# A change to a kernel

A Trainium2 kernel in Tile. Each change is traced through the code before it is run; then its result is given, and at the end why.

## The inputs

From the reference program:

~~~python
D_MODEL = 1024
BATCH = 1
SEQ = 512
DEPTH = 2
CTX_LEN = 256
GRID_W = 64
ROPE_THETA = 10000.0
NORM_EPS = 1e-6
QBLOCK = 128
HEAD_DIM = 64
GROUP_W = D_MODEL // 4
MIX_W = 4 * GROUP_W
A_HEADS = GROUP_W // HEAD_DIM
A_KV_HEADS = A_HEADS // 2
SSM_HEAD_DIM = 64
SSM_HEADS = GROUP_W // SSM_HEAD_DIM
SSM_STATE = 128
SSM_GROUPS = 2
SSM_CONV = 3
SSM_CHUNK = 64
SSM_CONV_CH = GROUP_W + 2 * SSM_GROUPS * SSM_STATE
C_HEADS = GROUP_W // HEAD_DIM
C_KV_HEADS = C_HEADS // 2
WINDOW = 128
MLA_HEADS = 4
MLA_V_DIM = GROUP_W // MLA_HEADS
MLA_NOPE = 64
MLA_ROPE = 32
MLA_Q_RANK = 192
MLA_KV_RANK = 128
D_FF = 2816
FFN_CONV = 3
A_COLS = (A_HEADS + 2 * A_KV_HEADS) * HEAD_DIM
B_COLS = GROUP_W + SSM_CONV_CH + 2 * SSM_HEADS
C_COLS = (C_HEADS + 2 * C_KV_HEADS) * HEAD_DIM
D_COLS = MLA_Q_RANK + MLA_KV_RANK + MLA_ROPE
IN_COLS = A_COLS + B_COLS + C_COLS + D_COLS
IN_SPLITS = [A_COLS, A_COLS + B_COLS, A_COLS + B_COLS + C_COLS]
~~~

The reference program's inputs, by name, type and shape:

~~~text
x: float32 [1, 512, 1024]
c: float32 [1, 1024]
ctx: float32 [1, 256, 1024]
c_ctx: float32 [1024]
norm1_w: float32 [2, 1024]
w_mod: float32 [2, 1024, 6144]
b_mod: float32 [2, 6144]
w_in: float32 [2, 1024, 2408]
attn_q_norm: float32 [2, 64]
attn_k_norm: float32 [2, 64]
ssm_conv_w: float32 [2, 768, 3]
ssm_conv_b: float32 [2, 768]
ssm_dt_bias: float32 [2, 2, 4]
ssm_a_log: float32 [2, 2, 4]
ssm_d: float32 [2, 4]
ssm_norm_w: float32 [2, 256]
win_sink: float32 [2, 4]
mla_q_norm: float32 [2, 192]
mla_w_uq: float32 [2, 192, 384]
mla_kv_norm: float32 [2, 128]
mla_w_ukv: float32 [2, 128, 512]
w_out: float32 [2, 1024, 1024]
norm2_w: float32 [2, 1024]
ffn_w_up: float32 [2, 1024, 5632]
ffn_conv_w: float32 [2, 2816, 3]
ffn_conv_b: float32 [2, 2816]
ffn_w_down: float32 [2, 2816, 1024]
final_norm_w: float32 [1024]
~~~

## The kernel

This version passes the check below. Parts that the changes do not touch are left out, as marked.

~~~python
from contextlib import ExitStack
import numpy as np
import concourse.bass as bass
import concourse.tile as tile
from concourse import mybir
from concourse._compat import with_exitstack
F32 = mybir.dt.float32
F32R = mybir.dt.float32r
BF16 = mybir.dt.bfloat16
I32 = mybir.dt.int32
AF = mybir.ActivationFunctionType
ALU = mybir.AluOpType
AX = mybir.AxisListType
D = 1024
SEQ = 512
CTX = 256
TOK = SEQ + CTX
DEPTH = 2
KD = D // 128
D_FF = 2816
NJ = D_FF // 128
HD = 64
GRID_W = 64
THETA = 10000.0
EPS = 1e-6
NEG = -1e30
QS = HD ** -0.5
DS = 96 ** -0.5
GROUPS = (2, 4, 6, 8, 10, 12, 14, 16, 19)
LOOK = 3
AHEAD = 10
NA, NC, NS = 0, 0, 12
WY = 4
WA, WC, WM, WD = 0.3, 0.3, 1.0, 1.0
N_S3 = 41
N_W4 = 16
N_TINY = 27
SD = (1, 3)
STEP = 256
NP1 = 8
WP = 0.3
WQ, DQ = 0, 0
V0, V1, HC = 3, 0, 12
TK = 2
POOLK = (1, 3, 5, 7)
UPS = [(j, i) for j in range(NJ) for i in (1, 0)]
LASTM = 4
HA, HB = 0, 2
H2 = [(slice(0, 256), 0), (slice(256, SEQ), 0)]
LAT = slice(0, SEQ)
CT = slice(SEQ, TOK)
SEG = [LAT, CT]
SEGW = [SEQ, CTX]
LC = [(LAT, 0), (CT, 1)]
PARTS = [
    ("n1", 8), ("n2", 8), ("bmod", 48), ("qn", 1), ("kn", 1), ("scw", 18), ("scb", 6), ("snw", 2),
    ("sd", 2), ("mqn", 2), ("mkn", 1), ("fcw", 66), ("fcb", 22), ("sink", 4), ("dtb", 8), ("alog", 8),
]
POFF = {}
_o = 0
for _n, _w in PARTS:
    POFF[_n] = (_o, _w)
    _o += _w
NPAR = _o
CONSTS = [("ident", 128), ("ones", 128), ("sel", 2), ("fnw", 8), ("cosA", 512), ("sinA", 512), ("cosM", 512),
          ("sinM", 512), ("uf", 128), ("ub", 128), ("bones", 128)]
N_CON0 = 266
COFF = {}
_o = 0
for _n, _w in CONSTS:
    COFF[_n] = (_o, _w)
    _o += _w
NCON = _o
SWAP16 = [(i + 16) % 32 for i in range(32)]
SWAP8 = [(i // 16) * 16 + (i + 8) % 16 for i in range(32)]
T_AQ, T_AK, T_CQ, T_CK, T_Z, T_X, T_B, T_C, T_DQ, T_DX, T_DKV = 0, 2, 3, 5, 6, 8, 10, 12, 14, 15, 16
NT_IN = 17
@with_exitstack
def trunk(ctx: ExitStack, tc: tile.TileContext, a, out):
    nc = tc.nc
    pe, act, dve, pool = nc.tensor, nc.scalar, nc.vector, nc.gpsimd
    P1 = ctx.enter_context(tc.tile_pool(name="keep", bufs=1))
    PW = ctx.enter_context(tc.tile_pool(name="work", bufs=2))
    PX = ctx.enter_context(tc.tile_pool(name="spill", bufs=1, space=bass.MemoryType.DRAM))
    xd = PX.tile([128, KD, TOK], F32, name="xd")
    PS = ctx.enter_context(tc.tile_pool(name="ps", bufs=2, space=bass.MemoryType.PSUM))
    def b2(name):
        return PS.tile([128, 1024], F32, tag="b2", name=name, bufs=2)
    def b1(name):
        return PS.tile([128, 512], F32, tag="b1", name=name, bufs=4)
    def acc(name, segs):
        return [b1(name)[:, 0:SEGW[s]] for s in segs]
    def acc2(name, segs):
        t = b2(name)
        return [t[:, SEG[s]] for s in segs]
    def s3(name, dt=F32, shape=(TOK,)):
        n = int(np.prod(shape))
        t = PW.tile([128, TOK], dt, tag="s3", name=name, bufs=N_S3)[:, :n]
        if len(shape) == 2:
            t = t.rearrange("p (a b) -> p a b", b=shape[1])
        elif len(shape) == 3:
            t = t.rearrange("p (a b c) -> p a b c", b=shape[1], c=shape[2])
        return t
    def w4(name, shape=(1024,), dt=F32R):
        n = int(np.prod(shape))
        t = PW.tile([128, 1024], dt, tag="w4", name=name, bufs=N_W4)[:, :n]
        if len(shape) == 2:
            t = t.rearrange("p (a b) -> p a b", b=shape[1])
        elif len(shape) == 3:
            t = t.rearrange("p (a b c) -> p a b c", b=shape[1], c=shape[2])
        return t
    def tiny(name, w=48):
        return PW.tile([128, 48], F32, tag="tiny", name=name, bufs=N_TINY)[:, :w]
    def mm(out, lhsT, rhs, start, stop, **kw):
        pe.matmul(out, lhsT, rhs, start=start, stop=stop, **kw)
    def split(hi, lo, src):
        act.copy(hi, src)
        dve.tensor_tensor(lo, src, hi.bitcast(F32), op=ALU.subtract)
    def psplit(hi, lo, src):
        act.copy(hi, src)
        pool.tensor_tensor(lo, src, hi.bitcast(F32), op=ALU.subtract)
    def run(*streams):
        live = [[g, w, 0.0] for g, w in streams]
        while live:
            s = min(live, key=lambda e: e[2])
            try:
                next(s[0])
                s[2] += 1.0 / s[1]
            except StopIteration:
                live.remove(s)
    def waits(n):
        for _ in range(n):
            yield
    def chain(*gens):
        for g in gens:
            yield from g
    x = []
    def get_x(src, sl=slice(0, TOK), new=True):
        if new:
            x[:] = [s3(f"x{m}") for m in range(KD)]
        for m in range(KD):
            nc.sync.dma_start(x[m][:, sl], src[:, m, sl])
    cT = P1.tile([128, KD, 2], F32, tag="cT", name="cT")
    con = P1.tile([128, NCON], F32, tag="con", name="con")
    par = [P1.tile([128, NPAR], F32, tag=f"par{l}", name=f"par{l}") for l in range(DEPTH)]
    cb = P1.tile([128, 3, 128], BF16, tag="cb", name="cb")
# ... lines 147 to 149 left out
    def C(n):
        o, w = COFF[n]
        return con[:, o:o + w]
    def par_at(l, n, i=0, w=1):
        o, _ = POFF[n]
        return par[l][:, o + i:o + i + w]
    ident, ones, bones = C("ident"), C("ones"), C("bones")
    cact = P1.tile([128, KD, 32], F32, tag="cact", name="cact")
    dve.memset(cact, 0.0)
    act.activation(cact[:, :, 0:2], cT, AF.Silu)
    mod = [P1.tile([128, 2, 48], F32, tag=f"mod{l}", name=f"mod{l}") for l in range(DEPTH)]
    def mod_chunks(l, chs):
        for ch in chs:
            ps = b1("psm")
            for c in range(2):
                for q in range(2):
                    wm = w4("wm", (4, 256), F32)
                    nc.sync.dma_start(wm, a["wmod"][l, 2 * ch + c, q])
                    for g in range(4):
                        mm(ps[32 * g:32 * g + 32, 256 * c:256 * c + 256], cact[:, 4 * q + g, :], wm[:, g, :], q == 0, q == 1,
                           tile_position=(0, 32 * g))
                yield
            row = s3("mrow", F32, (512,))
            act.copy(row, ps)
            for i in range(4):
                mm(ps[:, 2 * i:2 * i + 2], row[:, 128 * i:128 * i + 128], C("sel"), True, True)
            dve.tensor_tensor(
                mod[l][:, :, 4 * ch:4 * ch + 4], ps[:, 0:8].rearrange("p (i t) -> p t i", t=2),
                par_at(l, "bmod", 4 * ch, 4).unsqueeze(1).to_broadcast([128, 2, 4]), op=ALU.add)
            yield
    def mod_pool(l, chs):
        for hc in [2 * ch + c for ch in chs for c in range(2)]:
# ... lines 182 to 194 left out
            for t in range(2):
                for i in range(2):
                    mm(ps[:, 2 * t + i:2 * t + i + 1], accs[:, t, 128 * i:128 * i + 128], ones[:, 0:1], True, True)
            dve.tensor_tensor(
                mod[l][:, :, 2 * hc:2 * hc + 2], ps[:, 0:4].rearrange("p (t i) -> p t i", i=2),
                par_at(l, "bmod", 2 * hc, 2).unsqueeze(1).to_broadcast([128, 2, 2]), op=ALU.add)
            yield
    def load_w(src, n=KD * 128):
        raw = w4("raw", (1024,), F32)[:, :n]
        nc.sync.dma_start(raw, src)
        hl = (w4("whi")[:, :n], w4("wlo")[:, :n])
        split(*hl, raw)
        return hl
    def rstd_steps(ps, n, w, y):
        v, t = tiny("nv", w), tiny("nt", w)
        dve.tensor_scalar(v, ps[:, :w], 1.0 / n, EPS, op0=ALU.mult, op1=ALU.add)
        yield
        dve.tensor_scalar(t.bitcast(I32), v.bitcast(I32), 1, None, op0=ALU.logical_shift_right)
        yield
        dve.tensor_scalar(y.bitcast(I32), t.bitcast(I32), -1.0, float(0x5F3759DF), op0=ALU.mult, op1=ALU.add)
# ... lines 215 to 222 left out
    def rstd_cols(ps, n, w):
        y = tiny("ny", w)
        for _ in rstd_steps(ps, n, w, y):
            pass
        return y
    def bcast(cols, segs, tiles, heads=1):
        for s, ps in zip(segs, tiles):
            for i in range(SEGW[s] // 128):
                for e in range(heads):
                    j = (SEG[s].start // 128 + i) * heads + e
                    n = 128 // heads
                    src, dst = cols[:, j:j + 1].to_broadcast([128, n]), ps[n * e:n * e + n, 128 * i:128 * i + 128]
                    if heads == 1:
                        pe.transpose(dst, src, ident)
                    else:
                        mm(dst, src, ident, True, True, tile_position=(0, n * e))
        return tiles
    def tok_sums(ps, sqs, segs, rhs, w=1):
        for s in segs:
            for j in range(SEG[s].start // 128, SEG[s].stop // 128):
                for i, (sq, r) in enumerate(sqs):
                    mm(ps[:, w * j:w * j + w], sq[:r, 128 * j:128 * j + 128], rhs[:r, :], i == 0, i == len(sqs) - 1)
    class Norm:
        def __init__(self, parts, mods=None, srcs=()):
            self.parts, self.mods, self.srcs, self.ps, self.hls = parts, mods, srcs, None, None
            self.sq, self.hi, self.lo, self.t, self.gens = {}, [], [], {}, []
        def prefetch(self):
            self.hls = [load_w(src) for src in self.srcs]
        def start(self, i, wait=0):
            self.gens.append(self.stats(i, wait))
        def tick(self, n=1):
            for _ in range(n):
                if self.gens and next(self.gens[0], self) is self:
                    self.gens.pop(0)
        def drain(self):
            while self.gens:
                self.tick()
        def square(self, m, sl, eng):
            n = m if m in (0, 7) else 9
            if n == 9:
                sq = s3("sq")
            else:
                if n not in self.sq:
                    self.sq[n] = s3(f"sq{n}")
                sq = self.sq[n]
            act.activation(sq[:, sl], x[m][:, sl], AF.Square)
            if n == 9:
                eng.tensor_tensor(self.sq[0][:, sl], self.sq[0][:, sl], sq[:, sl], op=ALU.add)
        def stats(self, i, wait):
            for _ in range(wait):
                yield
            if self.ps is None:
                self.ps = b2("psnr")
            sl = self.parts[i][0]
# ... lines 277 to 282 left out
            y = tiny("ny", j1 - j0)
            yield from rstd_steps(ps, D, j1 - j0, y)
            for j in range(j0, j1):
                pe.transpose(self.ps[:, 128 * j:128 * j + 128], y[:, j - j0:j - j0 + 1].to_broadcast([128, 128]), ident)
            yield
        def scales(self, half):
            l, wname, isc, _ = self.mods
            if half == 0:
                self.sct = tiny("msc", 16).rearrange("p (s k) -> p s k", k=8)
            b = 4 * half
            dve.scalar_tensor_tensor(self.sct[:, :, b:b + 4], mod[l][:, :, isc * 8 + b:isc * 8 + b + 4], 1.0,
                                     par_at(l, wname, b, 4).unsqueeze(1).to_broadcast([128, 2, 4]),
                                     op0=ALU.add, op1=ALU.mult)
        def first(self, i, k):
            sl, s = self.parts[i]
            if i == 0 and k % 4 == 0:
                self.scales(k // 4)
            t = s3("ht")[:, :sl.stop - sl.start]
            dve.scalar_tensor_tensor(t, x[k][:, sl], self.sct[:, s, k:k + 1], self.ps[:, sl], op0=ALU.mult, op1=ALU.mult)
            self.t[i, k] = t
        def step(self, i, k):
# ... lines 304 to 319 left out
            else:
                act.activation(hi, t, AF.Identity, bias=sh)
                dve.scalar_tensor_tensor(lo, t, sh, hi.bitcast(F32), op0=ALU.add, op1=ALU.subtract)
    def first_item(norm, tiles, halfway=None):
        def load():
            if norm.hls is None:
                norm.prefetch()
            return norm.hls
# ... lines 328 to 372 left out
        return load, begin, 4
    def gemm(items):
        posts = []
        def step():
            for g in list(posts):
                if next(g, posts) is posts:
                    posts.remove(g)
        w = items[0][0]()
        for i, (_, begin, *late) in enumerate(items):
            late = late[0] if late else 0
            quanta, post = begin(w)
            for q, _ in enumerate(quanta):
                if q == late and i + 1 < len(items):
                    w = items[i + 1][0]()
                step()
                yield
            if next(post, posts) is not posts:
                posts.append(post)
        while posts:
            step()
            yield
# ... lines 394 to 407 left out
    def mixers(l, norm, halfway, mods):
# ... lines 409 to 412 left out
        QW = TOK if wc else SEQ
        def in_tile(t, segs, post, mw=128):
            def begin(hl):
                take, rest = post()
                return dense(take, hl, h, segs, mw, STEP), rest
            return (lambda: load_w(a["win"][l, t]), begin)
        def rope(dst, src, cos, sin, mask, rows=slice(0, 128)):
            sh = s3("rsh")
            dve.stream_shuffle(sh[rows, LAT], src[rows, LAT], mask)
            dve.tensor_tensor(dst[rows, LAT], src[rows, LAT], cos[rows], op=ALU.mult)
            pool.tensor_tensor(sh[rows, LAT], sh[rows, LAT], sin[rows], op=ALU.mult)
            dve.tensor_tensor(dst[rows, LAT], dst[rows, LAT], sh[rows, LAT], op=ALU.add)
        class Half:
            def __init__(self, prep, score, todo, vhl, yf, hh, tok0, sink, ctxq):
                self.__dict__.update(locals())
        def scores(hf, qi):
            hf.prep()
            ps = b2("pss")
            if hf.ctxq:
# ... lines 432 to 434 left out
                nm, sm, p = tiny("nm", 2), tiny("sm", 2), s3("p", F32, (2, CTX))
                dve.tensor_reduce(nm, v, axis=AX.X, op=ALU.max, negate=True)
                n, t0 = 2, 0
            else:
                width, t0 = hf.score(ps, qi)
                v = ps[:, :width].unsqueeze(1)
                nm, sm, p = tiny("nm", 1), tiny("sm", 1), s3("p", F32, (1, TOK))[:, :, :width]
                dve.tensor_reduce(nm, ps[:, :width], axis=AX.X, op=ALU.max, negate=True)
                n = width // 128
            w = 2 if hf.ctxq else 1
            sink = hf.sink()
            if sink is not None:
                dve.tensor_scalar(nm, nm, sink[1], None, op0=ALU.min)
            for i in range(w):
                act.activation(p[:, i], v[:, i], AF.Exp, bias=nm[:, i:i + 1], accum_out=sm[:, i:i + 1])
            if sink is not None:
                e = tiny("esk", 2)[:, :w]
                act.activation(e, nm, AF.Exp, bias=sink[0])
                dve.tensor_tensor(sm, sm, e, op=ALU.add)
            dve.reciprocal(sm, sm)
# ... lines 455 to 474 left out
                pt = b1("pspt")
                for j in range(j0, j1):
                    pe.transpose(pt[:, 128 * (j - j0):128 * (j - j0) + 128], p[:, 0, 128 * (j - t0):128 * (j - t0) + 128],
                                 ident)
                hi, lo = [hf.pa[i][:, j0:j1, qsl] if j0 < 4 else hf.pb[:, i, 0:j1 - 4, qsl] for i in range(2)]
                split(hi, lo, pt[:, 0:128 * (j1 - j0)].rearrange("p (j q) -> p j q", q=128))
        def values(hf):
            yp = b1("psy")
            vhl = hf.vhl()
            def pr(i, kt, c0, c1):
                if hf.ctxq:
                    return hf.pb[:, i, kt, c0:c1]
                return hf.pa[i][:, kt, c0:c1] if kt < 4 else hf.pb[:, i, kt - 4, c0:c1]
            for i, (kt, vj, c0, c1) in enumerate(hf.todo):
                last = i == len(hf.todo) - 1
                if not last:
                    mm(yp[:, c0:c1], vhl[:, vj, :], pr(0, kt, c0, c1), i == 0, False)
                mm(yp[0:64, c0:c1], vhl[:, vj, 0:64], pr(1, kt, c0, c1), False, False)
                if last:
                    mm(yp[:, c0:c1], vhl[:, vj, :], pr(0, kt, c0, c1), False, True)
            t = PW.tile([64, 256], F32, tag="yt", name="yt", bufs=1)
            act.copy(t, yp[64:128, 0:256])
            dve.tensor_tensor(hf.yf()[64 * hf.hh:64 * hf.hh + 64, hf.tok0:hf.tok0 + 256], yp[0:64, 0:256], t, op=ALU.add)
        def attention(halves):
            units = []
            for hf in halves:
                units += [(hf, 0)] if hf.ctxq else [(hf, 0), (hf, 1)]
            got = {}
            n = len(units)
            for i in range(n + LOOK + 1):
                for j in range(i, min(n, i + AHEAD + 1)):
                    units[j][0].prep()
                if i < n:
                    got[i] = scores(*units[i])
                j = i - LOOK - 1
                if j >= 0 and (j + 1 == n or units[j + 1][1] == 0):
                    values(units[j][0])
                j = i - LOOK
                if 0 <= j < n:
                    turn(*units[j], got.pop(j))
                yield
        ALL6 = [(j, j, 0, 256) for j in range(6)]
        CTX2 = [(0, 4, 0, 256), (1, 5, 0, 256)]
        def once(f):
            box = []
            def g():
                if not box:
                    box.append(f())
                return box[0]
            return g
        def gqa(q, k, vt, sinkp, banded, ys):
            kmap = [(0, 256, 0), (512, 256, 256), (256, 256, 512)] if banded else [(0, TOK, 0)]
            cpos = 256 if banded else 512
            pos = (0, 1, 4, 5)
            halves = []
            for kv in range(2):
                r0 = slice(64 * kv, 64 * kv + 64)
                def get_kv(r0=r0, kv=kv):
                    kh, kl = s3("kh", F32R), s3("kl", F32R)
                    for s0, n, d0 in kmap:
                        for r in (slice(0, 64), slice(64, 128)):
                            act.copy(kh[r, d0:d0 + n], k[r0, s0:s0 + n])
                        for r in (slice(0, 64), slice(64, 128)):
                            pool.tensor_tensor(kl[r, d0:d0 + n], k[r0, s0:s0 + n], kh[r0, d0:d0 + n].bitcast(F32),
                                              op=ALU.subtract)
                    vhl = s3("vhl", F32R, (6, 128))
                    psplit(vhl[:, :, 0:64], vhl[:, :, 64:128], vt[:, :, 64 * kv:64 * kv + 64])
                    ys.append(s3("yf"))
                    return kh, kl, vhl, ys[-1]
                get_kv = once(get_kv)
                for hh in range(2):
                    hd = 2 * kv + hh
                    rh = slice(64 * hh, 64 * hh + 64)
                    rl = slice(64 - 64 * hh, 128 - 64 * hh)
                    def get_q(kv=kv, rh=rh, rl=rl):
                        qh = s3("qh", F32R)
                        act.copy(qh[rh, :QW], q[kv][rh, :QW])
                        pool.tensor_tensor(qh[rl, :QW], q[kv][rh, :QW], qh[rh, :QW].bitcast(F32), op=ALU.subtract)
                        return qh
                    get_q = once(get_q)
                    def prep(get_kv=get_kv, get_q=get_q):
                        get_kv()
                        get_q()
                    def sink(hd=hd):
                        return None if sinkp is None else (sinkp[0][:, hd:hd + 1], sinkp[1][:, hd:hd + 1])
                    def sc_mm(ps, q0, c0, w, masks=(), get_kv=get_kv, get_q=get_q):
                        kh, kl = get_kv()[:2]
                        qh = get_q()
                        qs = slice(q0, q0 + 128)
                        for o in range(0, w, 512):
                            n = min(512, w - o)
                            mm(ps[:, o:o + n], qh[:, qs], kh[:, c0 + o:c0 + o + n], True, False)
                            ms = [m for m in masks if o <= m[1] < o + n]
                            mm(ps[:, o:o + n], qh[:, qs], kl[:, c0 + o:c0 + o + n], False, not ms)
                            for i, (mi, mo) in enumerate(ms):
                                mm(ps[:, mo:mo + 128], cb[:, 0, :], cb[:, mi, :], False, i == len(ms) - 1)
                    def vhl(get_kv=get_kv):
                        return get_kv()[2]
                    def yf(get_kv=get_kv):
                        return get_kv()[3]
                    for hb in range(2):
                        def score(ps, qi, hb=hb, sc_mm=sc_mm):
                            i = 2 * hb + qi
                            if not banded:
                                sc_mm(ps, 128 * i, 0, TOK)
                                return TOK, 0
                            t0, t1 = ((0, 4), (0, 5), (1, 6), (2, 6))[i]
                            masks = []
                            if i > 0:
                                masks.append((1, (pos[i - 1] - t0) * 128))
                            if i < 3:
                                masks.append((2, (pos[i + 1] - t0) * 128))
                            sc_mm(ps, 128 * i, 128 * t0, 128 * (t1 - t0), masks)
                            return 128 * (t1 - t0), t0
                        if banded:
                            todo = [(2, 4, 0, 256)]
                            for j in range(4):
                                qb = [b for b in range(2) if abs(2 * hb + b - j) <= 1]
                                if qb:
                                    todo.append((pos[j], j, 128 * qb[0], 128 * qb[-1] + 128))
                            todo.append((3, 5, 0, 256))
                        else:
                            todo = ALL6
                        halves.append(Half(prep, score, todo, vhl, yf, hh, 256 * hb, sink, False))
                    if wc:
                        def score(ps, qi, sc_mm=sc_mm):
                            sc_mm(ps, 512 + 128 * qi, cpos, CTX)
                        halves.append(Half(prep, score, CTX2, vhl, yf, hh, SEQ, sink, True))
            return attention(halves)
        qn = tiny("qn", 1)
        dve.tensor_scalar(qn, par_at(l, "qn"), QS, None, op0=ALU.mult)
        def a_post(dst, w, segs):
            def post():
                sq, qw = s3("sq"), s3("qw")
                def take(s, p):
                    act.activation(sq[:, SEG[s]], p, AF.Square)
                    act.activation(qw[:, SEG[s]], p, AF.Copy, scale=w)
                return take, rest(sq, qw)
            def rest(sq, qw):
                pn = b1("psn")
                tok_sums(pn, [(sq, 128)], segs, bones[:, 0:128:64], 2)
                y = rstd_cols(pn, HD, 12 if len(segs) > 1 else 8)
                rope(dst, qw, C("cosA"), C("sinA"), SWAP16)
                yield
                yield
                rs = bcast(y, segs, acc2("psr", segs), 2)
                dve.tensor_tensor(dst[:, LAT], dst[:, LAT], rs[0], op=ALU.mult)
                if len(segs) > 1:
                    dve.tensor_tensor(dst[:, CT], qw[:, CT], rs[1], op=ALU.mult)
                yield
            return post
        aq, ak = [s3("aq0"), s3("aq1")], s3("ak")
        cq, ck = [], []
        vta, vtc = [], []
        dtr = tiny("dtr", 48).rearrange("p (c e) -> p c e", e=8)
        a_tiles = [(qsegs, a_post(aq[i], qn, qsegs)) for i in range(2)]
        a_tiles.append((both, a_post(ak, par_at(l, "kn"), both)))
        a_items = [first_item(norm, a_tiles, halfway)]
        def v_item(j, box=[]):
            def load():
                if j == 0:
                    vta.append(s3("vta", F32, (6, 128)))
                    vtc.append(s3("vtc", F32, (6, 128)))
                    box[:] = [(k0, k1, load_w(a["wv"][l][:, 264 * k0:264 * k1], (k1 - k0) * 264))
                              for k0, k1 in ((0, 3), (3, 6), (6, 8))]
            def begin(_):
                pv = b1("psv")
                sl = slice(128 * j, 128 * j + 128)
                def quanta():
                    for k0, k1, hl in box:
                        for k in range(k0, k1):
                            wsl = slice((k - k0) * 264, (k - k0) * 264 + 264)
                            for jj, (hh, wi) in enumerate(((h[0], 0), (h[1], 0), (h[0], 1))):
                                mm(pv[:, 0:264], hh[k][:, sl], hl[wi][:, wsl], k == 0 and jj == 0,
                                   k == KD - 1 and jj == 2)
                        yield
                def post():
                    act.copy(vta[0][:, j, :], pv[:, 0:128])
                    act.copy(vtc[0][:, j, :], pv[:, 128:256])
                    dve.tensor_copy(dtr[:, j, :], pv[:, 256:264])
                    yield
                return quanta(), post()
            return load, begin
        v_items = [v_item(j) for j in range(6)]
        def c_post(sc, segs, box):
            def post():
                dst = s3("cqk")
                box.append(dst)
                qw = s3("qw", F32, (SEQ,))
                def take(s, p):
                    act.activation(dst[:, CT] if s else qw, p, AF.Copy, scale=sc)
                return take, rest(dst, qw)
            def rest(dst, qw):
                rope(dst, qw, C("cosA"), C("sinA"), SWAP16)
                yield
            return post
        c_items = [in_tile(T_CQ + i, qsegs, c_post(QS, qsegs, cq)) for i in range(2)]
        c_items.append(in_tile(T_CK, both, c_post(1.0, both, ck)))
        dq, dkv, d_low = [], [], []
        def d_post(box, segs, r, then=None):
            def post():
                box.append(s3("dlow"))
                t = box[-1]
                def take(s, p):
                    act.copy(t[0:r, SEG[s]], p[0:r])
                return take, then() if then else iter(())
            return post
        def norm_split(srcs, n, segs, res):
            W = TOK if len(segs) > 1 else SEQ
# ... lines 684 to 695 left out
            for t, r, w in srcs:
                hi, lo = s3("chi", F32R), s3("clo", F32R)
                for s, p in zip(segs, rs):
                    dve.scalar_tensor_tensor(t[:r, SEG[s]], t[:r, SEG[s]], w, p[:r], op0=ALU.mult, op1=ALU.mult)
                psplit(hi[:r, :W], lo[:r, :W], t[:r, :W])
                res.append((hi, lo))
            yield
        kr = []
        def q_then():
            mqn = tiny("mqn", 2)
            dve.tensor_scalar(mqn, par_at(l, "mqn", 0, 2), DS, None, op0=ALU.mult)
            kr.append(s3("kr"))
            rr = slice(64, 96)
            rope(kr[0], dq[1], C("cosM"), C("sinM"), SWAP8, rr)
            act.copy(kr[0][rr, CT], dq[1][rr, CT])
            yield from norm_split([(dq[0], 128, mqn[:, 0:1]), (dq[1], 64, mqn[0:64, 1:2])], 192, qsegs, d_low)
        ckv = []
        def kv_then():
            yield from norm_split([(dkv[0], 128, par_at(l, "mkn"))], 128, both, ckv)
        d_items = [in_tile(T_DQ, qsegs, d_post(dq, qsegs, 128)), in_tile(T_DX, both, d_post(dq, both, 96, q_then), 96),
                   in_tile(T_DKV, both, d_post(dkv, both, 128, kv_then))]
        zs, xbc = [], []
        hw = tiny("hw", 24)
        dve.tensor_scalar(hw, par_at(l, "scw", 0, 24), 0.5, None, op0=ALU.mult)
        def x_post(i, segs):
            W = TOK if len(segs) > 1 else SEQ
            def post():
                c = s3("cv")
                def take(s, p):
                    b, e, w = SEG[s].start, SEG[s].stop, SEGW[s]
                    act.activation(c[:, b:e], p, AF.Identity, bias=hw[:, 18 + i:19 + i], scale=hw[:, 3 * i + 1:3 * i + 2])
                    dve.scalar_tensor_tensor(c[:, b + 1:e], p[:, 0:w - 1], hw[:, 3 * i:3 * i + 1], c[:, b + 1:e],
                                             op0=ALU.mult, op1=ALU.add)
                    dve.scalar_tensor_tensor(c[:, b:e - 1], p[:, 1:w], hw[:, 3 * i + 2:3 * i + 3], c[:, b:e - 1],
                                             op0=ALU.mult, op1=ALU.add)
                return take, rest(c)
            def rest(c):
                dst, th = s3(f"xbc{i}"), s3("th")
                xbc.append(dst)
                act.activation(th[:, :W], c[:, :W], AF.Tanh)
                dve.scalar_tensor_tensor(dst[:, :W], th[:, :W], 1.0, c[:, :W], op0=ALU.add, op1=ALU.mult)
                yield
            return post
        def z_post():
            zs.append(s3("zs"))
            zh, th = s3("zh"), s3("th")
            def take(s, p):
                act.activation(th[:, SEG[s]], p, AF.Tanh, scale=0.5)
                act.activation(zh[:, SEG[s]], p, AF.Copy, scale=0.5)
            return take, z_rest(zh, th)
        def z_rest(zh, th):
            dve.scalar_tensor_tensor(zs[-1][:, :QW], th[:, :QW], 1.0, zh[:, :QW], op0=ALU.add, op1=ALU.mult)
            yield
        b_items = []
        for i in range(6):
            segs = both if i < 4 else qsegs
            b_items.append(in_tile(T_X + i, segs, x_post(i, segs)))
        b_items += [in_tile(T_Z + i, qsegs, z_post) for i in range(2)]
        y_b = []
        def c8(t):
            return t.rearrange("p (c e) -> p c e", e=8)
        def dch(t):
            return t.rearrange("p (d c h) -> p d c h", d=2, c=6)
        def cdh(t):
            return t.rearrange("p (c d h) -> p d c h", c=6, d=2)
        def col(t, d, c):
            return t[:, 24 * d + 4 * c:24 * d + 4 * c + 4]
        def scan():
            xs, bm, cm = xbc[0:2], xbc[2:4], xbc[4:6]
            v, e_, s_, r_, s2 = (tiny(n) for n in ("dtv", "dte", "dts", "dtp", "dt2"))
            dve.tensor_tensor(c8(v), dtr, par_at(l, "dtb", 0, 8).unsqueeze(1).to_broadcast([128, 6, 8]), op=ALU.add)
            act.activation(e_, v, AF.Abs)
            act.activation(e_, e_, AF.Exp, scale=-1.0)
            dve.tensor_scalar(s_, e_, 2.0, None, op0=ALU.add)
            dve.reciprocal(s_, s_)
            dve.tensor_tensor(s_, s_, e_, op=ALU.mult)
            dve.tensor_tensor(s2, s_, s_, op=ALU.mult)
            dve.tensor_scalar(r_, s2, 1.0 / 17, None, op0=ALU.mult)
            for n in (15, 13, 11, 9, 7, 5, 3):
                dve.scalar_tensor_tensor(r_, r_, 1.0 / n, s2, op0=ALU.add, op1=ALU.mult)
            dve.scalar_tensor_tensor(r_, r_, 1.0, s_, op0=ALU.add, op1=ALU.mult)
            dve.tensor_scalar(v, v, 0.0, None, op0=ALU.max)
            dt, an, dta = tiny("dt"), tiny("an", 8), tiny("dta")
            dve.scalar_tensor_tensor(dt, r_, 2.0, v, op0=ALU.mult, op1=ALU.add)
            act.activation(an, par_at(l, "alog", 0, 8), AF.Exp)
            dve.scalar_tensor_tensor(c8(dta), c8(dt), -1.0, an.unsqueeze(1).to_broadcast([128, 6, 8]),
                                     op0=ALU.mult, op1=ALU.mult)
            cs, tot, wd, dec, dtd = (tiny(n) for n in ("cs", "tot", "wd", "dec", "dtd"))
            ps = b1("pscs")
            for d in range(2):
                mm(ps[:, 24 * d:24 * d + 24], C("uf" if d == 0 else "ub"), c8(dta)[:, :, 4 * d:4 * d + 4], True, True)
            mm(ps[:, 48:96], ones, dta, True, True)
            act.copy(cs, ps[:, 0:48])
            act.copy(dch(tot), cdh(ps[:, 48:96]))
# ... lines 790 to 800 left out
            def xt(c):
                return xtk[c // 3][:, c % 3, :]
            def bt(c):
                return btk[c // 3][:, c % 3, :]
            def hs(c, d):
                return hin[2 * d + c // 3][:, c % 3, :]
# ... lines 807 to 816 left out
            def pass_on(i):
                for d in range(2):
# ... lines 819 to 823 left out
                    for g in range(2):
                        mm(ps[:, 128 * g:128 * g + 128], bt(c)[:, 128 * g:128 * g + 128], xw[:, 128 * g:128 * g + 128],
                           True, True)
                    for hd in range(4):
                        s64 = slice(64 * hd, 64 * hd + 64)
# ... lines 829 to 858 left out
            def weights(c, ecs, wm_):
# ... lines 860 to 862 left out
                for g in range(2):
                    mm(psg[:, 128 * g:128 * g + 128], bm[g][:, sl], cm[g][:, sl], True, True)
                for g in range(2):
                    dve.tensor_tensor(wm_[0][:, 2 * g:2 * g + 2, :], wm_[0][:, 2 * g:2 * g + 2, :],
# ... lines 867 to 872 left out
            def outputs(c, ecs, wm_):
                sl = slice(128 * c, 128 * c + 128)
                yp = [b1("psyb") for _ in range(2)]
                for hd in range(4):
# ... lines 877 to 879 left out
                    for i, d in enumerate(offs):
                        mm(o, hs(c, d)[:, 64 * hd:64 * hd + 64], ecs[d][:, 128 * hd:128 * hd + 128], i == 0,
                           False, tile_position=(0, r))
                    mm(o, xt(c)[:, 64 * hd:64 * hd + 64], wm_[0][:, hd, :], not offs, True, tile_position=(0, r))
                for t in range(2):
                    dve.scalar_tensor_tensor(y_b[t][:, sl], xs[t][:, sl], par_at(l, "sd", t), yp[t][:, 0:128],
                                             op0=ALU.mult, op1=ALU.add)
            seq = order if wc else order[2:]
# ... lines 888 to 923 left out
            for t in range(2):
                for s, r in zip(qsegs, rs):
                    dve.scalar_tensor_tensor(y_b[t][:, SEG[s]], y_b[t][:, SEG[s]], par_at(l, "snw", t), r, op0=ALU.mult,
                                             op1=ALU.mult)
            yield
        y_d = []
        mla_halves = []
        def mla_prologue():
            wq = [w4("wq", (2, 512)) for _ in range(2)]
            for i, (r, nm) in enumerate(((128, "wuqa"), (64, "wuqb"))):
# ... lines 934 to 951 left out
            def up_q(t):
                ps = acc("psq", qsegs)
                for i, r in ((0, 128), (1, 64)):
                    for jj, (wi, lo) in enumerate(((0, 0), (0, 1), (1, 0))):
                        for s, p in zip(qsegs, ps):
                            mm(p, wq[wi][:r, i, 128 * t:128 * t + 128], cqs[i][lo][:r, SEG[s]], i == 0 and jj == 0,
                               i == 1 and jj == 2)
                return ps
# ... lines 960 to 964 left out
                act.copy(qr[:, CT], ps[1])
            yield
            halves = mla_halves
            def pad_rows(t, w):
                pool.tensor_copy(t[96:128, :w].rearrange("p (a b) -> p a b", b=64),
                                 ident[96:128, 0:64].unsqueeze(1).to_broadcast([32, w // 64, 64]))
            for pr in range(2):
                def get_pair(pr=pr):
                    qps = up_q(pr)
                    r = []
                    for hh in range(2):
                        hd = 2 * pr + hh
                        rh = slice(64 * hh, 64 * hh + 64)
                        qh_, ql_ = s3("dqh", F32R), s3("dql", F32R)
                        for t in (qh_, ql_):
                            pad_rows(t, QW)
                        for s, p in zip(qsegs, qps):
                            split(qh_[0:64, SEG[s]], ql_[0:64, SEG[s]], p[rh])
                        q4 = qr[32 * hd:32 * hd + 32, :QW]
                        act.copy(qh_[64:96, :QW], q4)
                        dve.tensor_tensor(ql_[64:96, :QW], q4, qh_[64:96, :QW].bitcast(F32), op=ALU.subtract)
                        r.append([qh_, ql_])
                    kps = acc("psk", both)
                    for jj, (wi, hh) in enumerate(((0, ckh), (0, ckl), (1, ckh))):
                        for s, p in zip(both, kps):
                            mm(p, wk[:, wi, 128 * pr:128 * pr + 128], hh[:, SEG[s]], jj == 0, jj == 2)
                    for hh in range(2):
                        rh = slice(64 * hh, 64 * hh + 64)
                        kh_, kl_ = s3("dkh", F32R), s3("dkl", F32R)
                        for t in (kh_, kl_):
                            pad_rows(t, TOK)
                        for s, p in zip(both, kps):
                            split(kh_[0:64, SEG[s]], kl_[0:64, SEG[s]], p[rh])
                        psplit(kh_[64:96], kl_[64:96], kr[0][64:96])
                        r[hh] += [kh_, kl_]
                    y_d.append(s3("yf"))
                    return r, y_d[-1]
                get_pair = once(get_pair)
                for hh in range(2):
                    hd = 2 * pr + hh
                    def sc_mm(ps, q0, segs, get_pair=get_pair, hh=hh):
                        qh_, ql_, kh_, kl_ = get_pair()[0][hh]
                        qs = slice(q0, q0 + 128)
                        for jj, (q_, k_) in enumerate(((qh_, kh_), (ql_, kh_), (qh_, kl_))):
                            for o, sl in segs:
                                mm(ps[:, o:o + sl.stop - sl.start], q_[:, qs], k_[:, sl], jj == 0, jj == 2)
                    def yf(get_pair=get_pair):
                        return get_pair()[1]
                    def vhl(hd=hd):
                        return vd[hd]
                    def no_sink():
                        return None
                    for hb in range(2):
                        def score(ps, qi, hb=hb, sc_mm=sc_mm):
                            sc_mm(ps, 256 * hb + 128 * qi, ((0, LAT), (512, CT)))
                            return TOK, 0
                        halves.append(Half(get_pair, score, ALL6, vhl, yf, hh, 256 * hb, no_sink, False))
                    if wc:
                        def score(ps, qi, sc_mm=sc_mm):
                            sc_mm(ps, 512 + 128 * qi, ((0, CT),))
                        halves.append(Half(get_pair, score, CTX2, vhl, yf, hh, SEQ, no_sink, True))
            yield
        nsink = tiny("nsink", 4)
        dve.tensor_scalar(nsink, par_at(l, "sink", 0, 4), -1.0, None, op0=ALU.mult)
        y_a, y_c = [], []
        run((gemm(a_items + v_items), 1.0))
        def some_mods(n):
            for _ in range(min(n, len(mods))):
                i, hc = mods.pop(0)
                yield from mod_chunks(i, [hc])
        run((gqa(aq, ak, vta[0], None, False, y_a), 1.0), (gemm(c_items), 0.3), (some_mods(NA), WA))
        run((gqa(cq, ck[0], vtc[0], (par_at(l, "sink", 0, 4), nsink), True, y_c), 1.0),
            (gemm(d_items + b_items), 1.5), (some_mods(NC), WC))
        yhi, ylo = [], []
        def y_split(ys):
            for y in ys:
                yhi.append(s3("yhi", F32R))
                ylo.append(s3("ylo", F32R))
                psplit(yhi[-1][:, :QW], ylo[-1][:, :QW], y[:, :QW])
                yield
        def late():
            yield from waits(WY)
            yield from y_split(y_a + y_b + y_c)
        run((chain(scan(), late()), 1.0), (chain(some_mods(NS), mla_prologue(), attention(mla_halves)), WM))
        for y in y_d:
            yhi.append(s3("yhi", F32R))
            ylo.append(s3("ylo", F32R))
            split(yhi[-1][:, :QW], ylo[-1][:, :QW], y[:, :QW])
        get_x(a["xT"] if l == 0 else xd, slice(0, QW))
        norm2 = Norm(LC if wc else H2, (l, "n2", 4, 3), [a["wup"][l, j, i] for j, i in UPS[:3]])
        def out_tile(m, hl, sl, s, tick=False):
            ps = b1("pso")[:, :sl.stop - sl.start]
            for k in range(KD):
                if tick:
                    norm2.tick()
                for j, (wi, hh) in enumerate(((0, yhi), (0, ylo), (1, yhi))):
                    mm(ps, hl[wi][:, k * 128:k * 128 + 128], hh[k][:, sl], k == 0 and j == 0, k == KD - 1 and j == 2)
            dve.scalar_tensor_tensor(x[m][:, sl], ps, mod[l][:, s, 16 + m:17 + m], x[m][:, sl], op0=ALU.mult, op1=ALU.add)
            norm2.square(m, sl, pool)
        hls = {}
        def get_hl(m):
            if m < KD and m not in hls:
                hls[m] = load_w(a["wout"][l, m])
        for m in range(LASTM):
            get_hl(m)
            get_hl(m + 1)
            for sl, s in (LC if wc else LC[:1]):
                out_tile(m, hls[m], sl, s)
        for m in range(LASTM, KD):
            get_hl(m)
        for i, (sl, s) in enumerate(norm2.parts):
            for m in range(LASTM, KD):
                out_tile(m, hls[m], sl, s, i > 0)
                if m == LASTM and i == 0:
                    norm2.prefetch()
            if i == 0:
                norm2.start(0, 4)
        return norm2
    def ffn(l, norm, nxt, pool_chs):
        wc = l < DEPTH - 1
        segs = [0, 1] if wc else [0]
        W = TOK if wc else SEQ
        h = (norm.hi, norm.lo)
        def down(us, hls, last):
            for ss in ([[p] for p in nxt.parts] if last else [LC[:len(segs)]]):
                for m in range(KD):
                    if last:
                        ps = [b1("psd")[:, :ss[0][0].stop - ss[0][0].start]]
                    else:
                        ps = acc2("psd", segs)
                    if last:
                        nxt.tick(TK)
                    for i, u in enumerate(us):
                        for j, (wi, ui) in enumerate(((0, 0), (0, 1), (1, 0))):
                            for (sl, _), p in zip(ss, ps):
                                mm(p, hls[i][wi][:, 128 * m:128 * m + 128], u[ui][:, sl], i == 0 and j == 0,
                                   i == len(us) - 1 and j == 2)
                    for (sl, s), p in zip(ss, ps):
                        dve.scalar_tensor_tensor(x[m][:, sl], p, mod[l][:, s, 40 + m:41 + m], x[m][:, sl],
                                                 op0=ALU.mult, op1=ALU.add)
                        if last:
                            nxt.square(m, sl, pool)
                    if last and m == 0 and sl.start == 0:
                        nxt.prefetch()
                    yield
                if last and ss[0][0].start == 0:
                    nxt.start(0, 2)
        us, cs, hls = [], {}, {}
        def gate(j):
            def post():
                c = s3("fc")
                cs[j] = c
                def take(s, p):
                    b, e, w = SEG[s].start, SEG[s].stop, SEGW[s]
                    act.activation(c[:, b:e], p, AF.Identity, bias=par_at(l, "fcb", j),
                                   scale=par_at(l, "fcw", 3 * j + 1))
                    dve.scalar_tensor_tensor(c[:, b + 1:e], p[:, 0:w - 1], par_at(l, "fcw", 3 * j), c[:, b + 1:e],
                                             op0=ALU.mult, op1=ALU.add)
                    dve.scalar_tensor_tensor(c[:, b:e - 1], p[:, 1:w], par_at(l, "fcw", 3 * j + 2), c[:, b:e - 1],
                                             op0=ALU.mult, op1=ALU.add)
                return take, rest(c)
            def rest(c):
                act.activation(c[:, :W], c[:, :W], AF.Silu)
                yield
            return post
        def up(j):
            def post():
                def take(s, p):
                    c = cs[j][:, SEG[s]]
                    dve.tensor_tensor(c, c, p, op=ALU.mult)
                return take, rest()
            def rest():
                c = cs.pop(j)
                u = (s3("uhi", F32R), s3("ulo", F32R))
                split(u[0][:, :W], u[1][:, :W], c[:, :W])
                us.append(u)
                yield
            return post
        def up_item(j, i, post):
            def begin(hl):
                take, rest = post()
                return dense(take, hl, h, segs), rest
            return (lambda: load_w(a["wup"][l, j, i])), begin
        def down_item(j0, j1):
            def load():
                return [load_w(a["wdn"][l, j]) for j in range(j0, j1)]
            def begin(hls):
                return down(us[j0:j1], hls, j1 == NJ), iter(())
            return load, begin
        def post_of(j, i):
            return gate(j) if i else up(j)
# ... lines 1156 to 1162 left out
        items.append(down_item(start, NJ))
        run((gemm(items), 1.0), (mod_pool(l + 1, pool_chs), WP))
    def first_srcs(l):
        return [a["win"][l, t] for t in (T_AQ, T_AQ + 1, T_AK)]
    norm = Norm(LC, (0, "n1", 1, 0), first_srcs(0))
    chunks = mod_chunks(0, (2, 0, 3, 1))
    def one(n=1):
        for _ in range(3 * n):
            next(chunks)
    def ctx_sq():
        for m in range(KD):
            norm.square(m, CT, dve)
    x[:] = [s3(f"x{m}") for m in range(KD)]
    if V0 == 0:
        one(2)
        get_x(a["xT"], LAT, False)
    elif V0 == 1:
        one()
        get_x(a["xT"], LAT, False)
        one()
    elif V0 == 2:
        get_x(a["xT"], LAT, False)
        one(2)
    elif V0 == 3:
        one()
        get_x(a["xT"], LAT, False)
    if V1 == 0:
        norm.prefetch()
# ... lines 1191 to 1198 left out
    if V1 == 2:
        norm.prefetch()
    get_x(a["xT"], CT, False)
    ctx_sq()
    norm.start(1)
    def halfway(k):
        if k == HA:
            for _ in range(3):
                next(chunks)
        if k == HB:
            for _ in chunks:
                pass
            for t, src in ((con[:, N_CON0:], a["con"][:, N_CON0:]), (cb, a["cb"]), (par[1], a["par"][1])):
                t0 = t[:, 0, 0:1] if t is cb else t[:, 0:1]
                dve.tensor_copy(t0, mod[0][:, 0, HC:HC + 1])
                nc.sync.dma_start(t, src)
    for l in range(DEPTH):
# ... lines 1216 to 1219 left out
        pool_chs = [2, 3, 0, 1, *range(4, 12 - NP1)] if l + 1 < DEPTH else []
        norm = mixers(l, norm, None if l else halfway, mods)
        nxt = Norm(LC, (l + 1, "n1", 1, 0), first_srcs(l + 1)) if l + 1 < DEPTH else Norm(H2)
        ffn(l, norm, nxt, pool_chs)
# ... lines 1224 to 1235 left out
def _tables(n, rot_dim):
    rows = n // GRID_W
    row = np.repeat(np.arange(rows, dtype=np.float32), GRID_W)
    col = np.tile(np.arange(GRID_W, dtype=np.float32), rows)
    half = rot_dim // 2
    inv = np.power(np.float32(THETA), -np.arange(0, half, 2, dtype=np.float32) / np.float32(half)).astype(np.float32)
    ar, ac = row[:, None] * inv[None, :], col[:, None] * inv[None, :]
    ang = np.concatenate([ar, ar, ac, ac], axis=-1).astype(np.float32)
    q = rot_dim // 4
    sign = np.where((np.arange(rot_dim) // q) % 2 == 0, -1.0, 1.0).astype(np.float32)
    return np.cos(ang).T.astype(np.float32), (np.sin(ang) * sign).T.astype(np.float32)
def _layout(inp):
# ... lines 1248 to 1250 left out
    L = DEPTH
    def kt(w):
        return w.reshape(L, w.shape[1] // 128, 128, w.shape[2])
# ... lines 1254 to 1274 left out
    def put(n, arr):
        b, wd = POFF[n]
        p[:, :, b:b + wd] = arr
    def cols_(arr):
        return arr.reshape(L, -1, 128).transpose(0, 2, 1)
# ... lines 1280 to 1282 left out
    put("qn", np.tile(g["attn_q_norm"], (1, 2))[..., None])
    put("kn", np.tile(g["attn_k_norm"], (1, 2))[..., None])
# ... lines 1285 to 1293 left out
    put("fcb", cols_(g["ffn_conv_b"]))
    put("sink", g["win_sink"][:, None, :])
    put("dtb", g["ssm_dt_bias"].reshape(L, 1, 8))
    put("alog", g["ssm_a_log"].reshape(L, 1, 8))
    o["par"] = p
    c = np.zeros((128, NCON), f)
    def putc(n, arr):
        b, wd = COFF[n]
        c[:, b:b + wd] = arr
    ca, sa = _tables(SEQ, HD)
    cm, sm = _tables(SEQ, 32)
    putc("cosA", np.tile(ca, (2, 1)))
    putc("sinA", np.tile(sa, (2, 1)))
    putc("cosM", np.tile(cm, (4, 1)))
    putc("sinM", np.tile(sm, (4, 1)))
    i = np.arange(128)
    k_, l_ = i[:, None], i[None, :]
    putc("ident", np.eye(128, dtype=f))
    putc("uf", (k_ <= l_).astype(f))
# ... lines 1313 to 1320 left out
    o["con"] = c
    import ml_dtypes
    cbm = np.zeros((128, 3, 128), f)
    cbm[:, 0] = np.eye(128)
# ... lines 1325 to 1328 left out
def kernel(**inputs):
    import concourse.bacc as bacc
    from concourse.bass_utils import run_bass_kernel_spmd
    nc = bacc.Bacc("TRN2", target_bir_lowering=False, num_devices=1)
    lay = _layout(inputs)
    arrays, a = {}, {}
    for n, v in lay.items():
        arrays[f"in_{n}_dram"] = v
        a[n] = nc.dram_tensor(f"in_{n}_dram", v.shape, mybir.dt.from_np(v.dtype), kind="ExternalInput").ap()
    out = nc.dram_tensor("out_0_dram", (KD, 128, SEQ), F32, kind="ExternalOutput").ap()
    with tile.TileContext(nc, schedule_with_timeline_sim=True) as tc:
        trunk(tc, a, out)
    r = run_bass_kernel_spmd(nc, [arrays], core_ids=[0])
    got = np.asarray(r.results[0]["out_0_dram"])
    return np.ascontiguousarray(got.reshape(D, SEQ).T)[None]
~~~

## The check

Each version is built for the chip and then run in the instruction-level simulator with its race detector on. The run must end, and the outputs must be finite and agree with the reference within bounds. A version can fail by a data race, a semaphore race, a deadlock, NaN or inf, wrong values, a read of memory that it has not written, or a refusal by the build. The simulator fills memory that was never written with NaN and refuses most reads of bytes that still belong to an earlier tile. Tile gives a tile its slot at its first write; tiles of one tag take their slots in the order in which the code first writes them, while other ready work may be reordered; a deadlock over slots is found when the kernel is built.

## Change 1, to the kernel above

~~~diff
--- before.py
+++ after.py
@@ -1,4 +1,5 @@
 from contextlib import ExitStack
+from itertools import islice
 import numpy as np
 import concourse.bass as bass
 import concourse.tile as tile
@@ -39,7 +40,7 @@
 STEP = 256
 NP1 = 8
 WP = 0.3
-WQ, DQ = 0, 0
+WB = 1.0
 V0, V1, HC = 3, 0, 12
 TK = 2
 POOLK = (1, 3, 5, 7)
@@ -537,11 +538,13 @@
                         for r in (slice(0, 64), slice(64, 128)):
                             pool.tensor_tensor(kl[r, d0:d0 + n], k[r0, s0:s0 + n], kh[r0, d0:d0 + n].bitcast(F32),
                                               op=ALU.subtract)
+                    ys.append(s3("yf"))
+                    return kh, kl, ys[-1]
+                def get_v(kv=kv):
                     vhl = s3("vhl", F32R, (6, 128))
-                    psplit(vhl[:, :, 0:64], vhl[:, :, 64:128], vt[:, :, 64 * kv:64 * kv + 64])
-                    ys.append(s3("yf"))
-                    return kh, kl, vhl, ys[-1]
-                get_kv = once(get_kv)
+                    psplit(vhl[:, :, 0:64], vhl[:, :, 64:128], vt[0][:, :, 64 * kv:64 * kv + 64])
+                    return vhl
+                get_kv, get_v = once(get_kv), once(get_v)
                 for hh in range(2):
                     hd = 2 * kv + hh
                     rh = slice(64 * hh, 64 * hh + 64)
@@ -568,10 +571,9 @@
                             mm(ps[:, o:o + n], qh[:, qs], kl[:, c0 + o:c0 + o + n], False, not ms)
                             for i, (mi, mo) in enumerate(ms):
                                 mm(ps[:, mo:mo + 128], cb[:, 0, :], cb[:, mi, :], False, i == len(ms) - 1)
-                    def vhl(get_kv=get_kv):
+                    vhl = get_v
+                    def yf(get_kv=get_kv):
                         return get_kv()[2]
-                    def yf(get_kv=get_kv):
-                        return get_kv()[3]
                     for hb in range(2):
                         def score(ps, qi, hb=hb, sc_mm=sc_mm):
                             i = 2 * hb + qi
@@ -1027,14 +1029,16 @@
         nsink = tiny("nsink", 4)
         dve.tensor_scalar(nsink, par_at(l, "sink", 0, 4), -1.0, None, op0=ALU.mult)
         y_a, y_c = [], []
-        run((gemm(a_items + v_items), 1.0))
+        run((gemm(a_items), 1.0))
         def some_mods(n):
             for _ in range(min(n, len(mods))):
                 i, hc = mods.pop(0)
                 yield from mod_chunks(i, [hc])
-        run((gqa(aq, ak, vta[0], None, False, y_a), 1.0), (gemm(c_items), 0.3), (some_mods(NA), WA))
-        run((gqa(cq, ck[0], vtc[0], (par_at(l, "sink", 0, 4), nsink), True, y_c), 1.0),
-            (gemm(d_items + b_items), 1.5), (some_mods(NC), WC))
+        att = gqa(aq, ak, vta, None, False, y_a)
+        run((gemm(v_items), 1.0), (islice(att, LOOK), 0.2))
+        run((att, 1.0), (gemm(c_items), 0.3), (some_mods(NA), WA))
+        run((gqa(cq, ck[0], vtc, (par_at(l, "sink", 0, 4), nsink), True, y_c), 1.0),
+            (gemm(b_items[:6]), WB), (some_mods(NC), WC))
         yhi, ylo = [], []
         def y_split(ys):
             for y in ys:
@@ -1045,7 +1049,8 @@
         def late():
             yield from waits(WY)
             yield from y_split(y_a + y_b + y_c)
-        run((chain(scan(), late()), 1.0), (chain(some_mods(NS), mla_prologue(), attention(mla_halves)), WM))
+        run((chain(scan(), late()), 1.0), (chain(gemm(b_items[6:] + d_items), some_mods(NS), mla_prologue(),
+                                               attention(mla_halves)), WM))
         for y in y_d:
             yhi.append(s3("yhi", F32R))
             ylo.append(s3("ylo", F32R))
~~~

### Trace

1. The diff, hunk by hunk.
 - An `islice` import is added. `WQ, DQ` go and `WB = 1.0` arrives.
 - In `gqa`, `get_kv` loses the value split and returns `kh, kl, ys[-1]`. A new `get_v` writes `vhl` (tag `s3`) from `vt[0]`. `vhl = get_v`, and `yf` takes index 2.
 - In `mixers`, `v_items` run beside the first `LOOK` steps of attention A, which then continues with `c_items`. Attention C runs beside `b_items[:6]` only.
 - `b_items[6:] + d_items` move into the last run, ahead of `some_mods(NS)`, beside `chain(scan(), late())`. Tags touched: `s3` (41), `w4` (16), `tiny` (27), `b1` (4), `b2` (2).

2. Names. Does anything still use the old indices or `WQ`? `sc_mm` takes `get_kv()[:2]`, which is still `kh, kl`. `yf` takes `[2]`, which is `ys[-1]`. No printed line uses `WQ` or `DQ`. `vhl = get_v` is bound per `kv` after `once`, and each `Half` stores that object, so a later `kv` does not rebind it. Closed.

3. Is `vt[0]` filled before `get_v` runs? `vta` and `vtc` are appended in `v_item`'s `load()` when `j == 0`, at the first step of `gemm(v_items)`. `get_v` is reached only from `values`, through `vhl = hf.vhl()`. `values` needs `j = i - LOOK - 1 >= 0`, so i is at least 4. `islice(att, LOOK)` takes i = 0, 1, 2 and stops without drawing a fourth item. Those trips call `prep` (`get_kv`, `get_q`) and `scores`. `turn(*units[0])` comes at i = 3 in the next run. By then `run` has exhausted `gemm(v_items)`, so all six `act.copy(vta[0][:, j, :], ...)` are traced. `gqa` receives the lists, so building `att` before `vta[0]` exists is legal. Closed.

4. Operands of the split. `psplit` runs `pool.tensor_tensor(lo, src, hi...)` with `vt[0]`, an SBUF tile. The Trainium skill states that GpSimd cannot touch PSUM, and no PSUM operand enters here. Closed.

5. Are `dq`, `dkv`, `zs` and `ckv` there for their readers? `mla_prologue` is chained after the gemm holding `d_items`, so `d_low`, `ckv` and `kr` are filled when its body starts. `scan` reads `xbc[0:2]` and so on; the six are appended by `b_items[:6]`, which the C run exhausts. `zs` is appended by the z items, now beside `scan`; its reader is in the omitted lines 888 to 923. They come first in the moved gemm, but the order against that reader cannot be settled from print.

6. Where do the `h` tiles live? `h` is 8 `hi` and 8 `lo` tiles, read in full by every `in_tile`. Their allocation lines are left out, so the space decides. Bytes per partition:
 - `s3` 41 x 3072 = 125952 and `w4` 16 x 4096 = 65536.
 - `con`: 128+128+2+8+4x512+3x128 = 2698 columns = 10792. `par`: 205 x 4 x 2 = 1640.
 - `cb` 768, `tiny` 27 x 192 = 5184, `cact` 1024, `cT` 64, `mod` 768, `yt` 1024.
 
 The sum is 212752. The Trainium skill's SBUF page gives about 208 KiB usable, which is 212992. Sixteen tiles of 3072 bytes cannot sit elsewhere, and `w4` has 16 slots shared with the weights, so `h` holds 16 of the 41 `s3` slots. The change adds no bytes.

7. Slots in the A run. While `v_items` run: `h` 16, `aq` 2, `ak` 1, `vta` and `vtc` 2, `kh`/`kl` for two `kv` 4, `qh` about 3 through `AHEAD`, `p` 3. That is about 31. `yf` is not written before `values`, so it holds no slot. The total stays under 41. Closed.

8. Slots in the C run. The change takes `dq`, `dkv`, the `chi`/`clo` tiles, `kr` and `zs` out of this run, so pressure falls. Closed.

9. Slots in the last run, layer 0. Before the change the gemm with all d and b items ended in the C run, so `h` was dead before `scan` began. Now the final reader of `h` is `T_DKV`, the last item of the chained gemm.
 - At the start: `h` 16, `y_a` 2, `y_c` 2, `xbc` 6, which is 26. `y_a` and `y_c` are last read in `y_split`, after `scan`. `xbc` is read until `weights` and `outputs`.
 - `scan` adds tiles indexed `xtk[c // 3][:, c % 3, :]` (2), `btk` likewise (2) and `hin[2 * d + c // 3]` (4). Each is 3 x 256 = 768 columns, exactly the `s3` size; their allocation is omitted, but step 6 leaves no other room. The sum is 34.
 - `y_b` adds 2: 36. `ecs[d]` of 512 columns (2) and `wm_` (at least 1) add 3: 39.
 - The gemm adds `zs` 2, with `zh` and `th` for a time: 41. Then `dlow` for `T_DQ` and `T_DX` adds 2, `kr` 1, `dkv` 1, and `norm_split` in `q_then` adds `chi` and `clo` for two sources, 4.

10. Do those really coincide? Both streams carry weight 1.0, so they step alternately. The yields of `dense` and of `scan` are omitted, so the exact meeting point is not certain. Two cases bound it. If the gemm is slow, `scan` reaches `weights` and `outputs` while `h` is held, with `zs` present from the first two items: 41 before any d tile or temporary. If the gemm is quick, near its end the holdings are 26 + `xtk`/`btk` 4 + `zs` 2 + `kr` 1 + `dkv` 1 + `chi`/`clo` 4 = 38. Then `hin` 4 reaches 42 unless `scan` has barely entered `pass_on`.

11. Is the excess a wait or a cycle? A slot returns only after its tile's last reader. The readers that would free `h` are the matmuls of later items, whose `take` writes a new `s3` tile (`dlow`) in code order behind the `scan` tile that found no slot. `xbc`, `hin` and `y_b` are freed only by later `scan` steps, which also need new `s3` tiles. Since first writes of one tag keep code order, neither side can first-write a later `s3` tile past the ungranted one, and the build likely finds a deadlock.

12. `b1`, briefly. `outputs` takes two `psyb` and `weights` one `psg`, of 4 slots. `gemm` tiles may hold accumulators across yields, where `mod_chunks` held one `psm`. `dense` is omitted, so this is a second possible squeeze only.

13. Weighing. Data flow, names, indices and operands hold. The strongest fault is the 16 `h` slots carried into the `scan` run with `N_S3` still 41: counts of 41 to 44 against 41. Its timing rests on omitted yields, so it is likely but not certain. The forecast is a deadlock over `s3` slots at build. Should it pass, the riskiest access is the late `vt[0]` read, closed by the `i - LOOK - 1` test.

Verdict before the run: it deadlocks (chance of passing: 33 in 100).

### Result

The version deadlocked.

~~~text
DeadlockException: Deadlock detected!
Tile ec_3761 (needed by I-3762, InstActivation from kernel.py::847) is waiting for a slot of tag 's3' of pool 'work' (bufs=41); all of that tag's slots are held by dlow_3485, dlow_3656, ec_3535, ec_3637, hhi0_270, hhi1_271, hhi2_272, hhi3_273, hhi4_274, hhi5_275, hhi6_276, hhi7_277, hin_3257, hin_3258, hin_3259, hin_3260, hlo0_278, hlo1_279, hlo2_280, hlo3_281, hlo4_282, hlo5_283, hlo6_284, hlo7_285, xbc0_2120, xbc1_2361, xbc2_2592, xbc3_2819, xbc4_3040, xbc5_3165, xtk_3253, xtk_3254, yf_1897, yf_1918, yf_776, yf_789, z_3517, z_3630, z_3754, zs_3219, zs_3343.
Tile wm_4318 (needed by I-4319, InstDMACopy from kernel.py::168) is waiting for a slot of tag 'w4' of pool 'work' (bufs=16); all of that tag's slots are held by whi_3684, wlo_3685, wm_4116, wm_4122, wm_4138, wm_4144, wm_4184, wm_4190, wm_4212, wm_4218, wm_4251, wm_4257, wm_4266, wm_4272, wm_4299, wm_4305.
If the tiles on a line above must be live at the same time, raise bufs= for their tag or give some of them another tag.
  line 1344, in kernel: with tile.TileContext(nc, schedule_with_timeline_sim=True) as tc:
~~~

## Trying a fix

Steps 9 and 11 found it: on the `s3` line, `hhi0_270` to `hlo7_285` fill 16 of 41 slots beside `hin`, `xtk` and `xbc`, while `ec_3761` waits. The `w4` line's `whi_3684` likely follows. The moved `gemm` must be traced before `scan`; `N_S3` has no room to grow.

~~~diff
--- before.py
+++ after.py
@@ -1050,6 +1050,6 @@
             yield from waits(WY)
             yield from y_split(y_a + y_b + y_c)
-        run((chain(scan(), late()), 1.0), (chain(gemm(b_items[6:] + d_items), some_mods(NS), mla_prologue(),
-                                               attention(mla_halves)), WM))
+        run((gemm(b_items[6:] + d_items), 1.0))
+        run((chain(scan(), late()), 1.0), (chain(some_mods(NS), mla_prologue(), attention(mla_halves)), WM))
         for y in y_d:
             yhi.append(s3("yhi", F32R))
~~~

The last matmul on `h` is now traced before any `scan` tile, so the 16 slots can return without `scan` moving. The separate `gemm` starts from 26 tiles (`h` 16, `yf` 4, `xbc` 6), and its own tiles likely stay within 41. The final run then starts from the same long-lived tiles as in the passing kernel. The early value split and attention C keep their new places. What remains is a later fault in layer 1 that this deadlock hid. Chance of passing: 83 in 100.

The patched version passed the check.

The run confirms that ending this gemm before `scan` is traced removes the deadlock, and that no later fault shows in layer 1; nothing was run on a chip. The patch cures the fault and keeps the first `LOOK` steps of attention A beside `v_items`, the value split in `get_v`, and `gemm(b_items[:6])` beside attention C, but gives up tracing the z and d items beside `scan`. "The early value split" is wrong: the change makes that split later, since it moves it from `get_kv`, which `prep` calls, to `get_v`, which only `values` calls. That the separate gemm's own tiles stay within 41 rested on left-out lines of `dense` and `norm_split`; only the passing run shows that the slots suffice. "must be traced before `scan`" is too strong: no smaller reordering was tried.

## Why change 1 failed

The deciding rule is that first writes of one tag keep code order, over both streams of a `run`. A later tile of the moved gemm therefore queues behind the `scan` tile that found no slot, although the gemm holds the last readers of `h`. Which wait stops the last of those matmuls is not printed.

Before the change, `run` exhausted `gemm(d_items + b_items)` beside attention C, so every reader of `h` was traced before `scan` wrote its first tile.

On a chip. The build stops while the instructions are being ordered, so no program exists and nothing reaches a chip.

The trace in hindsight. The forecast was right, and by the right cause: step 9 (`h` kept alive into the `scan` run) and step 11 decided it. Step 9's total of 41 is right but its members are not: it counts "likewise (2)" for `btk` and "`y_b` adds 2", neither of which appears among the holders, and one `wm_`, whose allocation is left out and which may be one of the `z` tiles; the message has `z` 3 and `dlow` 2 in those five places. Step 11 is wrong that `y_b` is "freed only by later `scan` steps": `y_split(y_a + y_b + y_c)` in `late()` reads it after `scan`. Step 13's "counts of 41 to 44" is false: steps 9 and 10 give 41 and 42, and step 9's full list would reach 49. Steps 9 to 11 rested on left-out lines of `scan` and `dense`. The `b1` doubt of step 12 is not settled; the patched version does not put that gemm beside `scan`.

To carry over. When a change moves work to a later run, count per tag what its inputs keep alive there together with the other stream's tiles. Compare that with `bufs`, remembering that first writes of one tag keep code order across both streams. A count above `bufs` is only a wait if, each time a tile finds no slot, some held tile's last reader can still run; it is a deadlock when at some point every such reader depends on the waiting tile or on one queued behind it.
